# A change to a kernel

A Trainium2 kernel in Tile for eight cores. Each change is traced through the code before it is run; then its result is given, and at the end why.

## The inputs

From the reference program:

~~~python
D_MODEL = 1024
BATCH = 1
SEQ = 2048
DEPTH = 1
GRID_W = 64
CTX_LEN = 256
HEAD_DIM = 64
ATT_W = D_MODEL // 2
NA_HEADS = ATT_W // HEAD_DIM
NA_ROWS_MAX = 8
NA_COLS = 16
NA_QCOLS = 16
SG_W = D_MODEL // 4
SG_GROUPS = 4
SG_CHUNK = 128
CV_W = D_MODEL // 4
CV_GROUPS = 4
CV_KERNEL = 31
MIX_W = ATT_W + SG_W + CV_W
N_IN = 3 * ATT_W + 2 * SG_W + 2 * CV_W
D_FF = 256 * ((8 * D_MODEL // 3 + 255) // 256)
FFN_KERNEL = 3
EPS = 1e-6
NEG_INF = -1e30
kernel_name = "hybrid_natten_gmlp_conformer_dit"
_drawn_inputs = setup_float32
def setup_float32(seed: int = 0) -> dict:
    key = jax.random.key(0)
    ks = jax.random.split(key, 24)
    D = D_MODEL
    def n(k, shape, s):
        return jax.random.normal(k, shape, jnp.float32) * s
    return {
        "x": n(ks[0], (BATCH, SEQ, D), 1.0),
        "c": n(ks[1], (BATCH, D), 1.0),
        "ctx": n(ks[2], (BATCH, CTX_LEN, D), 1.0),
        "c_ctx": n(ks[3], (D,), 1.0),
        "ada_w": n(ks[4], (DEPTH, D, 6 * D), 0.5 * D ** -0.5),
        "ada_b": n(ks[5], (DEPTH, 6 * D), 0.02),
        "norm1_g": 1.0 + n(ks[6], (DEPTH, D), 0.05),
        "w_in": n(ks[7], (DEPTH, D, N_IN), D ** -0.5),
        "na_rpb": n(ks[8], (DEPTH, NA_HEADS, 2 * NA_ROWS_MAX - 1, 2 * NA_COLS - 1), 0.5),
        "sg_norm_g": 1.0 + n(ks[9], (DEPTH, SG_W), 0.05),
        "sg_norm_b": n(ks[10], (DEPTH, SG_W), 0.02),
        "sg_w": n(ks[11], (DEPTH, SG_GROUPS, SG_CHUNK, SG_CHUNK), SG_CHUNK ** -0.5),
        "sg_b": 1.0 + n(ks[12], (DEPTH, SG_GROUPS, SG_CHUNK), 0.1),
        "cv_w": n(ks[13], (DEPTH, CV_KERNEL, CV_W), CV_KERNEL ** -0.5),
        "cv_b": n(ks[14], (DEPTH, CV_W), 0.02),
        "cv_norm_g": 1.0 + n(ks[15], (DEPTH, CV_W), 0.05),
        "cv_norm_b": n(ks[16], (DEPTH, CV_W), 0.02),
        "w_out": n(ks[17], (DEPTH, MIX_W, D), MIX_W ** -0.5),
        "norm2_g": 1.0 + n(ks[18], (DEPTH, D), 0.05),
        "ffn_w_up": n(ks[19], (DEPTH, D, 2 * D_FF), D ** -0.5),
        "ffn_conv_w": n(ks[20], (DEPTH, FFN_KERNEL, D_FF), FFN_KERNEL ** -0.5),
        "ffn_conv_b": n(ks[21], (DEPTH, D_FF), 0.02),
        "ffn_w_down": n(ks[22], (DEPTH, D_FF, D), D_FF ** -0.5),
        "final_norm_g": 1.0 + n(ks[23], (D,), 0.05),
    }
def setup_float32(seed=0):
    import zlib
    import numpy as np
    out = dict(_drawn_inputs(seed))
    spreads = {}
    factors = {'ctx': 3.263,
     'norm1_g': 4.757,
     'na_rpb': 7.868,
     'sg_norm_g': 8.0,
     'sg_norm_b': 22.964,
     'sg_b': 5.053,
     'cv_b': 48.034,
     'cv_norm_g': 51.378,
     'cv_norm_b': 174.631,
     'norm2_g': 3.609,
     'ffn_conv_b': 26.999}
    for name, (base, spread) in spreads.items():
        noise = np.random.default_rng([zlib.crc32(name.encode()), seed]).standard_normal(out[name].shape)
        drawn = base * np.exp(spread * noise) if base else spread * noise
        out[name] = __import__('jax').numpy.asarray(drawn.astype(out[name].dtype))
    for name, factor in factors.items():
        out[name] = (out[name] * factor).astype(out[name].dtype)
    return out
def setup_inputs():
    return {k: jnp.asarray(v).astype(jnp.bfloat16) for k, v in setup_float32(0).items()}
~~~

## The kernel

This version passes the check below. Parts that the changes do not touch are left out, as marked.

~~~python
import contextlib
import numpy as np
import ml_dtypes
import concourse.bass as bass
import concourse.tile as tile
from concourse import mybir
from concourse.libnrt import (
    PhysicalAddress,
    get_dma_mask_from_physical,
    logical_to_physical_core_id,
)
F32 = mybir.dt.float32
BF = mybir.dt.bfloat16
ACT = mybir.ActivationFunctionType
ALU = mybir.AluOpType
AX = mybir.AxisListType
ALL = ("core_a", "core_b", "hbm")
NC8 = [list(range(8))]
HS = 664
def input_shard_spec():
    return {
        "ctx": (None, ALL, None),
    }
# ... lines 24 to 36 left out
def _edge_table():
    e = np.ones((8, 128, 2), np.float32)
    e[0, :, 0] = 0.0
    e[7, :, 1] = 0.0
    return e
def _peer(arm, r):
    base = arm.logical - arm.logical % 8
    ph = logical_to_physical_core_id(base + r, arm.node_id_4, trn_type="TRN2")
    return PhysicalAddress.from_phys(ph, node_id=arm.node_id_4), get_dma_mask_from_physical(
        arm.pa.phys, ph
    )
def _pick(mask, n):
    es = [e for e in range(16) if mask >> e & 1][:n]
    assert len(es) == n, (hex(mask), n)
    return sum(1 << e for e in es)
def _two_masks(m1, m2):
    if bin(m1).count("1") <= bin(m2).count("1"):
        a = _pick(m1, 8)
        b = _pick(m2 & ~a, 8)
    else:
        b = _pick(m2, 8)
        a = _pick(m1 & ~b, 8)
    return a, b
def kernel(tc, ins, outs):
    nc = tc.nc
# ... lines 62 to 64 left out
    ENG = mybir.EngineType
# ... lines 66 to 68 left out
    tab_d = nc.dram_tensor("rpb_tab", [32 * (8 * HS + 1)], BF)
    vd = nc.dram_tensor("v_rows", [768, 520], BF)
    outbuf = nc.dram_tensor("outbuf", [8, 256, 1024], BF)
    es = contextlib.ExitStack()
    with es:
        es.enter_context(tc.manual_schedule(engines={ENG.Pool, ENG.SP}))
        cp = es.enter_context(tc.sbuf_pool(name="const", bufs=1))
        AR = es.enter_context(tc.sbuf_pool(name="arena", bufs=1))
        tp = es.enter_context(tc.sbuf_pool(name="tmp", bufs=2))
        class Region:
            def __init__(self, base, size):
                self.cur, self.end = base, base + size
            def tile(self, shape, dt=BF, name="t"):
                n = int(np.prod(shape[1:])) * mybir.dt.size(dt)
                n = (n + 31) // 32 * 32
                off = self.cur
                self.cur += n
                assert self.cur <= self.end, (name, self.cur, self.end)
                return AR.tile(shape, dt, name=name, offset=off)
        def tmp(n=256, dt=F32):
            return tp.tile([128, 288], F32, tag="f", name="ftmp", bufs=6)[:, 0:n]
        K = 1024
        w_in = Region(0, 40 * K).tile([128, 8, 2560], BF, name="w_in")
        w_out = Region(40 * K, 16 * K).tile([128, 8, 1024], BF, name="w_out")
        diag = Region(64 * K, 16 * K).tile([128, 62, 128], BF, name="diag")
        ada2 = Region(80 * K, 8 * K).tile([128, 8, 512], BF, name="ada2")
        EA = Region(88 * K, 20 * K)
        A = Region(109 * K, 40 * K)
        mod_a1 = cp.tile([128, 8, 4], F32, name="mod_a1")
        mod_a2 = cp.tile([128, 8, 4], F32, name="mod_a2")
        kvc = cp.tile([128, 8, 8, 32], BF, name="kvc")
        kall = cp.tile([128, 3, 4, 256], BF, name="kall")
        eprev = cp.tile([128, 8], BF, name="eprev")
        enext = cp.tile([128, 8], BF, name="enext")
# ... lines 103 to 114 left out
        rowsc = cp.tile([16, 128], BF, name="rowsc")
        rows0 = cp.tile([64, 128], BF, name="rows0")
        ident = cp.tile([128, 128], BF, name="ident")
        act.dma_start(out=rowsc[0:8], in_=ins["c"][0].rearrange("(a b) -> a b", b=128))
        act.dma_start(out=rowsc[8:16], in_=ins["c_ctx"][:].rearrange("(a b) -> a b", b=128))
        act.dma_start(out=ident[:], in_=ident_d[:, :])
        xs = EA.tile([128, 2, 1024], BF, name="xs")
        xh = EA.tile([64, 1024], BF, name="xh")
        ada1 = EA.tile([128, 8, 256], BF, name="ada1")
        ada_src = ins["ada_w"][0].rearrange("(k p) c -> p k c", p=128)
        def load_x(j):
            sp.dma_start(out=xs[:, j, :], in_=x2d[bass.ds(spid * 256 + 128 * j, 128), :])
        def load_ada1(k):
            sp.dma_start(out=ada1[:, k : k + 4], in_=ada_src[:, k : k + 4, bass.ds(spid * 256, 256)])
# ... lines 129 to 138 left out
        rows2 = cp.tile([62, 128], BF, name="rows2")
        sp.dma_start(out=rows2[:], in_=ins["cv_w"][0].rearrange("k (a b) -> (k a) b", b=128))
        tb = A.tile([8, HS], BF, name="tb")
# ... lines 142 to 146 left out
        def load_win(lo):
            for k in range(8):
                sp.dma_start(out=w_in[:, k, lo : lo + 512], in_=win_src[:, k, lo : lo + 512])
# ... lines 150 to 156 left out
        mask = A.tile([128, 2, 480], BF, name="mask")
# ... lines 158 to 161 left out
        biash = [A.tile([128, 8, 736], BF, name=f"bias{i}") for i in range(2)]
        def load_bias(half):
            for rq in range(4):
                off = 32 + (3 - rq) * 40 + (7 if half else 15)
                sp.dma_start(
                    out=biash[half][
                        rq * 32 : rq * 32 + 32, :, half * 256 : half * 256 + 480
                    ],
                    in_=bass.AP(tab_d, off, [[8 * HS, 32], [HS, 8], [1, 480]]),
                )
# ... lines 172 to 174 left out
        rows1 = cp.tile([102, 128], BF, name="rows1")
# ... lines 176 to 183 left out
        sgw = A.tile([128, 4, 128], BF, name="sgw")
        sp.dma_start(out=sgw[:], in_=ins["sg_w"][0].rearrange("g p q -> p g q"))
        sng = A.tile([128, 256], BF, name="sng")
        snb = A.tile([128, 256], BF, name="snb")
        sp.dma_start(out=sng[:], in_=ins["sg_norm_g"][0:1, :].partition_broadcast(128))
        sp.dma_start(out=snb[:], in_=ins["sg_norm_b"][0:1, :].partition_broadcast(128))
        edge = cp.tile([128, 2], F32, name="edge")
        sp.dma_start(out=edge[:], in_=edge_d[bass.ds(spid, 1), :, :].rearrange("o p c -> (o p) c"))
        eps = cp.tile([128, 1], F32, name="eps")
        dve.memset(eps[:], 1e-6)
        junk = cp.tile([128, 1], F32, name="junk")
        act.activation(junk[:], eps[:], ACT.Tanh)
        ones = cp.tile([128, 128], BF, name="ones")
        dve.memset(ones[:], 1.0)
        bd = cp.tile([128, 128], BF, name="bd")
        dve.memset(bd[:], 0.0)
        dve.memset(bd[0:64, 0:64], 1.0 / 64)
        dve.memset(bd[64:128, 64:128], 1.0 / 64)
        nhalf = cp.tile([128, 1], F32, name="nhalf")
        dve.memset(nhalf[:], -0.5)
        onesf = cp.tile([128, 128], F32, name="onesf")
        dve.memset(onesf[:], 1.0)
        bd2 = cp.tile([128, 2], BF, name="bd2")
        dve.memset(bd2[:], 0.0)
        dve.memset(bd2[0:64, 0:1], 1.0 / 64)
        dve.memset(bd2[64:128, 1:2], 1.0 / 64)
        ss = cp.tile([128, 3], F32, name="ss")
        dve.memset(ss[:], 1.0)
        p1 = es.enter_context(contextlib.ExitStack())
        ps = p1.enter_context(tc.psum_pool(name="ps1", bufs=8))
        def mm_tile(shape, dt=F32, name="mm"):
            return ps.tile(shape, dt, tag="a", name=name, bufs=8)
        colsc = cp.tile([128, 16], F32, name="colsc")
        p0 = mm_tile([128, 16], BF)
        pe.transpose(p0[:], rowsc[:], ident[0:16, 0:16])
        dve.tensor_copy(out=colsc[:], in_=p0[:])
        th = cp.tile([128, 16], F32, name="th")
        act.activation(th[:], colsc[:], ACT.Tanh, scale=0.5)
        dve.scalar_tensor_tensor(
            out=th[:], in0=th[:], scalar=1.0, in1=colsc[:], op0=ALU.add, op1=ALU.mult
        )
        cs = cp.tile([128, 8, 2], BF, name="cs")
        dve.tensor_scalar(
            out=cs[:].rearrange("p k s -> p s k"),
            in0=th[:].rearrange("p (s k) -> p s k", s=2),
            scalar1=0.5, scalar2=None, op0=ALU.mult,
        )
        pm = mm_tile([128, 4])
        for i in range(2):
            for k in range(8):
# ... lines 234 to 237 left out
        mm1 = cp.tile([128, 4], F32, name="mm1")
        dve.tensor_copy(out=mm1[:], in_=pm[:])
        identf = cp.tile([128, 128], F32, name="identf")
        dve.tensor_copy(out=identf[:], in_=ident[:])
        xsq = EA.tile([128, 1024], BF, name="xsq")
        xsq2 = EA.tile([128, 1024], BF, name="xsq2")
        act.activation(xsq[:], xs[:, 0, :], ACT.Square, accum_out=ss[:, 0:1])
        dve.tensor_tensor_reduce(
            out=xsq2[:], in0=xs[:, 1, :], in1=xs[:, 1, :], scale=1.0, scalar=0.0, op0=ALU.mult,
            op1=ALU.add, accum_out=ss[:, 1:2],
        )
        act.activation(xsq[0:64, :], xh[:], ACT.Square, accum_out=ss[0:64, 2:3])
        dve.tensor_scalar(
            out=ss[:], in0=ss[:], scalar1=1.0 / 1024, scalar2=1e-6, op0=ALU.mult, op1=ALU.add
        )
        rs1 = cp.tile([128, 3], F32, name="rs1")
        qz = cp.tile([128, 8, 256], BF, name="qz")
# ... lines 255 to 262 left out
        xT = cp.tile([128, 8, 320], BF, name="xT")
# ... lines 264 to 286 left out
        RSb = EA.tile([128, 320], BF, name="RSb")
        act.copy(RSb[:], prs[:])
        xnT = EA.tile([128, 8, 320], BF, name="xnT")
# ... lines 290 to 294 left out
        cols0 = cp.tile([128, 64], F32, name="cols0")
# ... lines 296 to 298 left out
        cols2 = cp.tile([128, 62], F32, name="cols2")
# ... lines 300 to 302 left out
        mod1 = cp.tile([128, 16, 2], F32, name="mod1")
# ... lines 304 to 307 left out
        A1 = cp.tile([128, 8, 2], F32, name="A1")
# ... lines 309 to 313 left out
        hT = A.tile([128, 8, 320], BF, name="hT")
        for k in range(8):
# ... lines 316 to 319 left out
            if k % 4 == 3:
                act.activation(
                    hT[:, k, 0:288], xnT[:, k, 0:288], ACT.Identity, bias=mod1[:, k, 0:1],
                    scale=A1[:, k, 0:1],
                )
            else:
                dve.tensor_scalar(
                    out=hT[:, k, 0:288], in0=xnT[:, k, 0:288], scalar1=A1[:, k, 0:1],
                    scalar2=mod1[:, k, 0:1], op0=ALU.mult, op1=ALU.add,
                )
        def winmm(p, col, lo, hi):
            for k in range(8):
                pe.matmul(
                    p, lhsT=w_in[:, k, col : col + 128], rhs=hT[:, k, lo:hi],
                    start=(k == 0), stop=(k == 7),
                )
        kvc_m = A.tile([128, 8, 32], BF, name="kvc_m")
        pc = mm_tile([128, 8, 32])
        for t in range(8):
            winmm(pc[:, t, :], 512 + t * 128, 288, 320)
# ... lines 340 to 344 left out
        vown = cp.tile([128, 2, 520], BF, name="vown")
        dve.memset(vown[:], 1.0)
        for t in range(4):
            p = mm_tile([128, 256])
            winmm(p[:], 512 + t * 128, 0, 256)
            if t % 2 == 0:
                dve.tensor_copy(out=kall[:, 1, t, :], in_=p[:])
            else:
                act.copy(kall[:, 1, t, :], p[:])
        for j in range(2):
            p = mm_tile([128, 512])
            for k in range(8):
                pe.matmul(
# ... lines 358 to 360 left out
            o_ = vown[:, j, :].rearrange("p (h e) -> p h e", e=65)
            i_ = p[:].rearrange("p (h e) -> p h e", e=64)
            dve.tensor_copy(out=o_[:, 0:4, 0:64], in_=i_[:, 0:4])
            act.copy(o_[:, 4:8, 0:64], i_[:, 4:8])
        for i in range(62):
            dve.tensor_scalar(
                out=diag[:, i, :], in0=ident[:], scalar1=cols2[:, i : i + 1], scalar2=None,
                op0=ALU.mult,
            )
        def neighbours(sem, to_prev, to_next):
            for arm in tc.SwitchCoreId([ENG.Pool], n=256):
                r = arm.logical % 8
                pp, m1 = _peer(arm, (r + 7) % 8)
                pn, m2 = _peer(arm, (r + 1) % 8)
                a, b = _two_masks(m1, m2)
                trs = []
                for m, pa_, lst in ((a, pp, to_prev), (b, pn, to_next)):
                    for src, dst in lst:
                        sub = _pick(m, 8 // len(lst))
                        m &= ~sub
                        trs.append(
                            bass.RemoteDMATransfer(
                                dma_engine_mask=sub, srcs=[src],
                                dsts=[bass.Dst(dst, rid=pa_.rid, pnc=pa_.pnc, write_sem=sem.sem)],
                            )
                        )
                cc.remote_dma_fused(trs)
        def vdv(i):
            return vd[256 * i : 256 * i + 256, :].rearrange("(j p) f -> p j f", p=128)
        EB = Region(88 * K, 21 * K)
        PTs = [EB.tile([128, 6, 128], BF, name=f"PT{i}") for i in range(3)]
        Pb = [EB.tile([128, 744], BF, name=f"P{i}") for i in range(3)]
        vL = [EB.tile([128, 4, 520], BF, name=f"vL{i}") for i in range(2)]
        for pb in Pb:
            pool.memset(pb[:, 736:744], 0.0)
        sp.dma_start(out=vdv(1), in_=vown[:])
# ... lines 397 to 403 left out
        def load_v(half):
            for g in range(4):
                sp.dma_start(
                    out=vL[half][0:120, g, :],
                    in_=bass.AP(
                        vd, (192 * g + 24 * half) * 520, [[64 * 520, 3], [520, 40], [1, 520]]
                    ),
                )
# ... lines 412 to 418 left out
        sgb = A.tile([128, 2, 128], BF, name="sgb")
# ... lines 420 to 430 left out
        def load_up(i):
            w = Region(up_off[i] * K, 8 * K).tile([128, 2, 8, 256], BF, name=f"w_up{i}")
            for s in (1, 0):
                for k in range(0, 8, 2):
                    sp.dma_start(
                        out=w[:, s, k : k + 2],
                        in_=up_src[:, k : k + 2, s * 2816 + i * 256 : s * 2816 + i * 256 + 256],
                    )
            w_up[i] = w
# ... lines 440 to 454 left out
        vc = cp.tile([128, 2, 520], BF, name="vc")
        dve.memset(vc[:], 1.0)
        kc_v = kvc[:].rearrange("p t r c -> p t (r c)")
        uT = A.tile([128, 2, 256], BF, name="uT")
        for t in range(2):
            p = mm_tile([128, 256])
            winmm(p[:], 1536 + t * 128, 0, 256)
            act.activation(uT[:, t, :], p[:], ACT.Gelu_apprx_tanh)
        vn = A.tile([128, 2, 256], BF, name="vn")
        for j in range(2):
            p = mm_tile([128, 256])
            for k in range(8):
                pe.matmul(
# ... lines 468 to 472 left out
            st = tp.tile([128, 6], F32, name="st", bufs=2)
            dve.bn_stats(st[:], gv)
            ag = tp.tile([128, 2], F32, name="ag", bufs=2)
            dve.bn_aggr(ag[:], st[:])
            dve.tensor_scalar(
                out=ag[:, 1:2], in0=ag[:, 1:2], scalar1=1e-6, scalar2=None, op0=ALU.add
            )
            rv = tp.tile([128, 1], F32, name="rv", bufs=2)
            pool.tensor_tensor(out=rv[:], in0=ag[:, 1:2], in1=nhalf[:], op=ALU.pow)
            gb = tp.tile([128, 256], BF, name="gb", bufs=2)
            dve.tensor_scalar(
                out=gb[:], in0=gv, scalar1=ag[:, 0:1], scalar2=rv[:], op0=ALU.subtract,
                op1=ALU.mult,
            )
            dve.tensor_tensor(out=gb[:], in0=gb[:], in1=sng[:], op=ALU.mult)
            dve.tensor_tensor(out=vn[:, j, :], in0=gb[:], in1=snb[:], op=ALU.add)
        for half in range(2):
            pv_ = mm_tile([128, 4, 128], BF)
            for t in range(4):
                pe.transpose(pv_[:, t, :], kc_v[:, 4 + t, half * 128 : half * 128 + 128], ident[:])
            dve.tensor_copy(
                out=vc[:, half, :].rearrange("p (h e) -> p h e", e=65)[:, :, 0:64],
                in_=pv_[:].rearrange("p t (s e) -> p (t s) e", e=64),
            )
        cols1 = cp.tile([128, 102], F32, name="cols1")
        p1_ = mm_tile([128, 102], BF)
        pe.transpose(p1_[:], rows1[:], ident[0:102, 0:102])
        dve.tensor_copy(out=cols1[:], in_=p1_[:])
        wsT = A.tile([128, 4, 128], BF, name="wsT")
        p3 = mm_tile([128, 4, 128], BF)
        for g in range(4):
            pe.transpose(p3[:, g, :], sgw[:, g, :], ident[:])
        dve.tensor_copy(out=wsT[:], in_=p3[:])
        hc = A.tile([128, 2, 288], BF, name="hc")
        fs = {}
        def f_gate(t):
            pg = mm_tile([128, 288])
            winmm(pg[:], 2304 + t * 128, 0, 288)
            sg_ = tmp(288)
            act.activation(sg_, pg[:], ACT.Tanh, scale=0.5)
            fs["sg"] = sg_
        def f_a(t):
            pa = mm_tile([128, 288])
            winmm(pa[:], 2048 + t * 128, 0, 288)
            sg_ = fs["sg"]
            for lo, hi, o in ((0, 256, 16), (256, 272, 0), (272, 288, 272)):
                dve.scalar_tensor_tensor(
                    out=hc[:, t, o : o + hi - lo], in0=sg_[:, lo:hi], scalar=1.0, in1=pa[:, lo:hi],
                    op0=ALU.add, op1=ALU.mult,
                )
            dve.tensor_scalar(
                out=hc[:, t, 0:16], in0=hc[:, t, 0:16], scalar1=edge[:, 0:1], scalar2=None,
                op0=ALU.mult,
            )
            dve.tensor_scalar(
                out=hc[:, t, 272:288], in0=hc[:, t, 272:288], scalar1=edge[:, 1:2], scalar2=None,
                op0=ALU.mult,
            )
        def f_mod2():
            pm2 = mm_tile([128, 4])
            for i in range(4):
                for k in range(8):
# ... lines 535 to 538 left out
            mm2 = cp.tile([128, 4], F32, name="mm2")
# ... lines 540 to 549 left out
        p2x = es.enter_context(contextlib.ExitStack())
        ps2 = p2x.enter_context(tc.psum_pool(name="ps2", bufs=1, reuse_waits="tile"))
        mixT = cp.tile([128, 8, 256], BF, name="mixT")
        def fill_tile(shape, dt=F32, name="fl"):
            return ps2.tile(shape, dt, tag="a", name=name, bufs=2)
        st_ = {}
        def unit_a(n):
            half, h = n // 8, n % 8
            c0 = 24 * half
            lo, cx, s0_ = (512, 256, 256) if half else (32, 512, 32)
            t = h // 2
            S = ps2.tile([128, 1024], F32, tag="S", name="S", bufs=2)
            lhs = qz[:, h, half * 128 : half * 128 + 128]
            for i in range(3):
                pe.matmul(
                    S[:, lo + 160 * i : lo + 160 * i + 160], lhsT=lhs,
                    rhs=kall[:, i, t, :].rearrange("p (r c) -> p r c", c=64)[:, :, c0 : c0 + 40],
                    start=True, stop=True,
                )
            pe.matmul(S[:, cx : cx + 256], lhsT=lhs, rhs=kc_v[:, t, :], start=True, stop=True)
            mn = tp.tile([128, 1], F32, name="mn", bufs=4)
            dve.tensor_tensor_reduce(
                out=S[:, s0_ : s0_ + 736], in0=S[:, s0_ : s0_ + 736],
                in1=biash[half][:, h, :], scale=1.0,
                scalar=3e38, op0=ALU.add, op1=ALU.min, accum_out=mn[:],
            )
            P = Pb[n % 3]
            act.activation(P[:, 0:736], S[:, s0_ : s0_ + 736], ACT.Exp, bias=mn[:], scale=-1.0)
            st_[n] = P
        def unit_b(n):
            P = st_.pop(n)
            half = n // 8
            l0, x0 = (256, 0) if half else (0, 480)
            pT = ps2.tile([128, 6, 128], BF, tag="pT", name="pT", bufs=1)
            for i in range(6):
                o = l0 + 120 * i if i < 4 else x0 + 128 * (i - 4)
                pe.transpose(pT[:, i, :], P[:, o : o + 128], ident[:])
            PT = PTs[n % 3]
            if n % 4 == 2:
                act.copy(PT[:], pT[:])
            else:
                dve.tensor_copy(out=PT[:], in_=pT[:])
            st_[n] = PT
        def unit_c(n):
            half, h = n // 8, n % 8
            if h % 4 == 0:
                st_["oq"] = ps2.tile([128, 4, 65], F32, tag="oq", name="oq", bufs=1)
            oq = st_["oq"]
            PT = st_.pop(n)
            for i in range(6):
                kk = 120 if i < 4 else 128
                vt = vL[half][0:120, i] if i < 4 else vc[:, i - 4]
                pe.matmul(
                    oq[:, h % 4, :], lhsT=PT[0:kk, i, :], rhs=vt[:, h * 65 : h * 65 + 65],
                    start=(i == 0), stop=(i == 5),
                )
            if h % 4 == 3:
                att = tp.tile([128, 4, 64], BF, name="att", bufs=2)
                rc = tp.tile([128, 4], F32, name="rc", bufs=2)
                dve.reciprocal(rc[:], oq[:, :, 64])
                dve.tensor_tensor(
                    out=att[:], in0=oq[:, :, 0:64],
                    in1=rc[:].unsqueeze(2).broadcast_to([128, 4, 64]), op=ALU.mult,
                )
                st_["att"] = att
        def unit_d(n):
            half, h = n // 8, n % 8
            att = st_.pop("att")
            pA = fill_tile([128, 2, 128], BF, name="pA")
            for i in range(2):
                pe.transpose(
                    pA[:, i, :], att[:, 2 * i : 2 * i + 2, :].rearrange("p h e -> p (h e)"), ident[:]
                )
            t0_ = h // 4 * 2
            act.copy(
                mixT[:, t0_ : t0_ + 2, :].rearrange("p t (r c) -> p t r c", c=64)[
                    :, :, :, half * 32 : half * 32 + 32
                ],
                pA[:].rearrange("p t (r c) -> p t r c", c=32),
            )
        yc = EB.tile([128, 2, 256], F32, name="yc")
        ycb = EB.tile([128, 2, 256], BF, name="ycb")
        def f_conv(t, part):
            if part == 0:
                fs["cv"] = fill_tile([128, 256])
            p = fs["cv"]
            for i in range(part * 4, min(31, part * 4 + 4)):
                pe.matmul(
                    p[:], lhsT=diag[:, 2 * i + t, :], rhs=hc[:, t, 1 + i : 257 + i],
                    start=(i == 0), stop=(i == 30),
                )
            if part < 7:
                return None
            def ev():
                act.activation(yc[:, t, :], p[:], ACT.Identity, bias=cols1[:, t : t + 1])
                dve.tensor_scalar(
                    out=ycb[:, t, :], in0=p[:], scalar1=cols1[:, t : t + 1], scalar2=None, op0=ALU.add
                )
            return ev
        def f_sgu(t):
            p = fill_tile([128, 2, 128])
            for j in range(2):
                for g in range(2):
                    pe.matmul(
                        p[g * 64 : g * 64 + 64, j, :],
                        lhsT=vn[:, j, (2 * t + g) * 64 : (2 * t + g) * 64 + 64],
                        rhs=wsT[:, 2 * t + g, :], start=True, stop=True,
                    )
            def ev():
                mx = tmp()
                dve.tensor_tensor(
                    out=mx.rearrange("p (a b) -> p a b", a=2), in0=p[:],
                    in1=sgb[:, t, :].unsqueeze(1).broadcast_to([128, 2, 128]), op=ALU.add,
                )
                pool.tensor_tensor(out=mixT[:, 4 + t, :], in0=mx, in1=uT[:, t, :], op=ALU.mult)
            return ev
        rsx = Region(109 * K, K).tile([128, 2, 4, 64], BF, name="rsx")
        tt = A.tile([128, 2, 256], BF, name="tt")
        vr = cp.tile([128, 2, 4], F32, name="vr")
        def f_gln1(t):
            p = fill_tile([128, 256])
            pe.matmul(p[:], lhsT=bd[:], rhs=ycb[:, t, :], start=True, stop=True)
            def ev():
                dve.tensor_tensor(out=yc[:, t, :], in0=yc[:, t, :], in1=p[:], op=ALU.subtract)
                def ev2():
                    act.activation(ycb[:, t, :], yc[:, t, :], ACT.Square)
                return ev2
            return ev
        def f_gln2(t):
            p = fill_tile([128, 2, 2])
            for j in range(2):
                pe.matmul(
                    p[:, j, :], lhsT=ycb[:, t, j * 128 : j * 128 + 128], rhs=bd2[:], start=True,
                    stop=True,
                )
            def ev():
                dve.tensor_scalar(
                    out=vr[:, t, :], in0=p[:].rearrange("p a b -> p (a b)"), scalar1=1e-6,
                    scalar2=None, op0=ALU.add,
                )
                pool.tensor_tensor(
                    out=vr[:, t, :], in0=vr[:, t, :], in1=nhalf[:].broadcast_to([128, 4]), op=ALU.pow
                )
                pool.tensor_copy(
                    out=rsx[:, t], in_=vr[:, t, :].unsqueeze(2).broadcast_to([128, 4, 64])
                )
            return ev
        def f_gln3(t):
            p = fill_tile([128, 2, 128])
            rv_ = rsx[:, t].rearrange("p (a g) e -> p a (g e)", g=2)
            for a in range(2):
                pe.matmul(p[:, a, :], lhsT=rv_[:, a, :], rhs=ident[:], start=True, stop=True)
            def ev():
                dve.tensor_tensor(
                    out=yc[:, t, :], in0=yc[:, t, :], in1=p[:].rearrange("p a c -> p (a c)"),
                    op=ALU.mult,
                )
                pool.tensor_scalar(
                    out=yc[:, t, :], in0=yc[:, t, :], scalar1=cvh[:, t : 1 + t],
                    scalar2=cvh[:, 2 + t : 3 + t], op0=ALU.mult, op1=ALU.add,
                )
                return ev2
            def ev2():
                return ev3
            def ev3():
                act.activation(tt[:, t, :], yc[:, t, :], ACT.Tanh)
                return ev4
            def ev4():
                dve.scalar_tensor_tensor(
                    out=mixT[:, 6 + t, :], in0=tt[:, t, :], scalar=1.0, in1=yc[:, t, :], op0=ALU.add,
                    op1=ALU.mult,
                )
            return ev
        Breg = Region(88 * K, 61 * K)
        mod2 = cp.tile([128, 32], F32, name="mod2")
        A2 = cp.tile([128, 8], F32, name="A2")
        x1T = Region(149 * K, 8 * K).tile([128, 8, 256], F32, name="x1T")
        sq2 = Region(157 * K, 4 * K).tile([128, 8, 256], BF, name="sq2")
        cvh = cp.tile([128, 4], F32, name="cvh")
        dve.tensor_scalar(out=cvh[:], in0=cols1[:, 2:6], scalar1=0.5, scalar2=None, op0=ALU.mult)
        def f_mod2b():
            dve.tensor_tensor(
                out=mod2[:], in0=mod_a2[:].rearrange("p r c -> p (r c)"), in1=cols0[:, 16:48],
                op=ALU.add,
            )
            dve.scalar_tensor_tensor(
                out=A2[:], in0=mod2[:, 16:24], scalar=1.0, in1=cols0[:, 56:64], op0=ALU.add,
                op1=ALU.mult,
            )
        def hv(ap, half):
            return ap.rearrange("p (r a c) -> p a r c", a=2, c=32)[:, half]
        def hc_(ap):
            return ap.rearrange("p (r c) -> p r c", c=32)
        def wout(half, t, alloc):
            p = alloc([128, 128], name="W")
            for n, k in enumerate((4, 5, 6, 7, 0, 1, 2, 3)):
                pe.matmul(
                    p[:], lhsT=w_out[:, k, t * 128 : t * 128 + 128], rhs=hv(mixT[:, k, :], half),
                    start=(n == 0), stop=(n == 7),
                )
            def ev():
                dve.scalar_tensor_tensor(
                    out=hv(x1T[:, t, :], half), in0=hc_(p[:]), scalar=mod2[:, t : t + 1],
                    in1=hv(xT[:, t, 0:256], half), op0=ALU.mult, op1=ALU.add,
                )
                return ev2
            def ev2():
                act.activation(
                    hc_(sq2[:, t, half * 128 : half * 128 + 128]), hv(x1T[:, t, :], half), ACT.Square
                )
            return ev
        h2 = Region(161 * K, 5 * K).tile([128, 8, 258], BF, name="h2")
        def norm2_a(half, alloc):
            p = alloc([128, 1], name="N2")
            for t in range(8):
                pe.matmul(
                    p[:], lhsT=sq2[:, t, half * 128 : half * 128 + 128], rhs=ones[:, 0:1],
                    start=(t == 0), stop=(t == 7),
                )
            v2 = tp.tile([128, 1], F32, name="v2", bufs=2)
            dve.tensor_scalar(
                out=v2[:], in0=p[:], scalar1=1.0 / 1024, scalar2=1e-6, op0=ALU.mult, op1=ALU.add
            )
            pool.tensor_tensor(out=v2[:], in0=v2[:], in1=nhalf[:], op=ALU.pow)
            fs["v2"] = v2
        def norm2_b(half, alloc):
            dg = tmp(128)
            dve.tensor_scalar(out=dg, in0=identf[:], scalar1=fs["v2"][:], scalar2=None, op0=ALU.mult)
            rs2 = alloc([128, 128], name="R2")
            pe.matmul(rs2[:], lhsT=onesf[:], rhs=dg, start=True, stop=True)
            return lambda t: norm2_t(half, rs2, t)
        def norm2_t(half, rs2, t):
            ht = tmp(128)
            dve.scalar_tensor_tensor(
                out=hc_(ht), in0=hv(x1T[:, t, :], half), scalar=A2[:, t : t + 1], in1=hc_(rs2[:]),
                op0=ALU.mult, op1=ALU.mult,
            )
            act.activation(
                hv(h2[:, t, 1:257], half), hc_(ht), ACT.Identity, bias=mod2[:, 8 + t : 9 + t]
            )
        for h in range(8):
            pool.tensor_tensor(
                out=biash[1][:, h, 256:736], in0=biash[1][:, h, 256:736], in1=mask[:, 1], op=ALU.add
            )
        fill = [lambda c=c: f_conv(0, c) for c in range(8)]
        fill += [
            lambda: f_conv(1, 0), lambda: f_conv(1, 1), lambda: f_gln1(0), lambda: f_conv(1, 2),
            lambda: f_conv(1, 3), lambda: f_conv(1, 4), lambda: f_gln2(0), lambda: f_conv(1, 5),
            lambda: f_conv(1, 6), lambda: f_conv(1, 7), lambda: f_sgu(0), lambda: f_gln3(0),
            lambda: f_gln1(1), lambda: f_sgu(1), lambda: f_mod2b(), lambda: f_gln2(1),
            lambda: None, lambda: None, lambda: None, lambda: f_gln3(1), lambda: None, lambda: None,
            lambda: None, lambda: None,
        ] + [lambda t=t: wout(0, t, fill_tile) for t in range(8)]
        fill = iter(fill)
        pend = []
        def nf():
            g = next(fill, None)
            new = []
            if g is not None:
                new.append(g())
            for e in pend:
                new.append(e())
            pend[:] = [e for e in new if e is not None]
        mtx = tc.manual_schedule(engines={ENG.PE, ENG.DVE, ENG.Activation, ENG.Pool, ENG.SP})
        mtx.__enter__()
        unit_a(0)
        unit_a(1)
        for n in range(17):
            if n < 14:
                unit_a(n + 2)
            nf()
            if n < 16:
                unit_b(n)
            if n % 4 == 1 and n > 1:
                unit_d(n - 2)
            nf()
            if n:
                unit_c(n - 1)
        nf()
        unit_d(15)
        while pend:
            nf()
        rest = list(fill)
        assert not rest
        p2x.close()
        for i in range(1, 9):
            load_up(i)
        hff = Breg.tile([128, 22, 256], BF, name="hff")
        dn_src = ins["ffn_w_down"][0].rearrange("(f p) c -> p f c", p=128)
        w_dn = {}
        def load_dn(i, reg):
            w = reg.tile([128, 2, 1024], BF, name=f"w_dn{i}")
            for f in range(2):
                sp.dma_start(out=w[:, f, :], in_=dn_src[:, 2 * i + f, :])
            w_dn[i] = w
        for i in range(11):
            load_dn(i, Breg)
        p3x = es.enter_context(contextlib.ExitStack())
        ps3 = p3x.enter_context(tc.psum_pool(name="ps3", bufs=8, reuse_waits="tile"))
        def pb_tile(shape, dt=F32, name="pb"):
            return ps3.tile(shape, dt, tag="a", name=name, bufs=8)
        NU = 8
        Us = {}
        def up_half(half, f0, f1):
            for f in range(f0, f1):
                if f % 2 == 0 and half == 0:
                    Us[f // 2] = pb_tile([128, 2, 256], name="U2")
                p = Us[f // 2]
                for k in range(8):
                    pe.matmul(
                        hv(p[:, f % 2, :], half),
                        lhsT=w_up[f // 2][:, 1, k, (f % 2) * 128 : (f % 2) * 128 + 128],
                        rhs=hv(h2[:, k, 1:257], half), start=(k == 0), stop=(k == 7),
                    )
        for t in range(8):
            fill = iter([lambda: wout(1, t, pb_tile)])
            nf()
            if t == 0:
                norm2_a(0, pb_tile)
# ... lines 869 to 872 left out
        fill = iter([])
# ... lines 874 to 886 left out
        esrc = cp.tile([128, 2, 8], BF, name="esrc")
        dve.tensor_copy(out=esrc[:, 0, :], in_=h2[:, :, 1])
        dve.tensor_copy(out=esrc[:, 1, :], in_=h2[:, :, 256])
        neighbours(s_e, [(esrc[:, 0, :], enext[:])], [(esrc[:, 1, :], eprev[:])])
        cc.wait_inc(s_e, 16, acquire=[eprev[:], enext[:]])
# ... lines 892 to 894 left out
        dve.tensor_scalar(
            out=h2[:, :, 0], in0=eprev[:], scalar1=edge[:, 0:1], scalar2=None, op0=ALU.mult
        )
        dve.tensor_scalar(
            out=h2[:, :, 257], in0=enext[:], scalar1=edge[:, 1:2], scalar2=None, op0=ALU.mult
        )
        for f in range(22):
            w = w_up[f // 2]
            cw = (f % 2) * 128
            if f < NU:
                U = Us[f // 2][:, f % 2, :]
            else:
                Ut = pb_tile([128, 256], name="U")
                U = Ut[:]
                for k in range(8):
                    pe.matmul(
                        U, lhsT=w[:, 1, k, cw : cw + 128], rhs=h2[:, k, 1:257], start=(k == 0),
                        stop=(k == 7),
                    )
            G = pb_tile([128, 258], name="G")
            for k in range(8):
                pe.matmul(
                    G[:], lhsT=w[:, 0, k, cw : cw + 128], rhs=h2[:, k, :], start=(k == 0),
                    stop=(k == 7),
                )
            t0 = tmp()
            act.activation(
                t0, G[:, 0:256], ACT.Identity, scale=cols1[:, 28 + f : 29 + f],
                bias=cols1[:, 6 + f : 7 + f],
            )
            for kk in (1, 2):
                dve.scalar_tensor_tensor(
                    out=t0, in0=G[:, kk : kk + 256],
                    scalar=cols1[:, 28 + 22 * kk + f : 29 + 22 * kk + f], in1=t0, op0=ALU.mult,
                    op1=ALU.add,
                )
            s0 = tmp()
            act.activation(s0, t0, ACT.Silu)
            dve.tensor_tensor(out=hff[:, f, :], in0=U, in1=s0, op=ALU.mult)
        act.activation(junk[:], hff[:, 21, 0:1], ACT.Square)
        act.activation(junk[:], junk[:], ACT.Sqrt)
        RS = Region(157 * K, 4 * K)
        so = [s_o0, s_o1, s_o2]
        for q, (o, n) in enumerate(((0, 128), (128, 64), (192, 64))):
            pss = pb_tile([128, 1], name="pss")
            pt = pb_tile([128, 1024], BF, name="ptr")
            Ds = {}
            def down(t, lo, hi):
                if lo == 0:
                    Ds[t] = pb_tile([128, 128], name="D")
                for f in range(lo, hi):
                    pe.matmul(
                        Ds[t][:, 0:n], lhsT=w_dn[f // 2][:, f % 2, t * 128 : t * 128 + 128],
                        rhs=hff[:, f, o : o + n], start=(f == 0), stop=(f == 21),
                    )
            def post_a(t):
                x2 = tmp(n)
                dve.scalar_tensor_tensor(
                    out=x2, in0=Ds[t][:, 0:n], scalar=mod2[:, 24 + t : 25 + t],
                    in1=x1T[:, t, o : o + n], op0=ALU.mult, op1=ALU.add,
                )
                sqo = tp.tile([128, 128], BF, name="sqo", bufs=3)
                act.activation(sqo[:, 0:n], x2, ACT.Square)
                xg = tp.tile([128, 128], BF, name="xg", bufs=3)
                dve.tensor_scalar(
                    out=xg[:, 0:n], in0=x2, scalar1=cols1[:, 94 + t : 95 + t], scalar2=None,
                    op0=ALU.mult,
                )
                Ds[t] = (sqo, xg)
            def post_b(t):
                sqo, xg = Ds.pop(t)
                pe.transpose(pt[0:n, t * 128 : t * 128 + 128], xg[:, 0:n], ident[:])
                pe.matmul(
                    pss[0:n, :], lhsT=sqo[:, 0:n], rhs=ones[:, 0:1], start=(t == 0), stop=(t == 7)
                )
# ... lines 970 to 972 left out
            for t in range(8):
                down(t, 20 if q == 0 and t < 3 else 0, 22)
                post_a(t)
                if t:
                    post_b(t - 1)
            post_b(7)
            rso = tp.tile([128, 1], F32, name="rso", bufs=2)
            act.activation(rso[0:n], pss[0:n], ACT.Sqrt, bias=eps[0:n], scale=1.0 / 1024)
            dve.reciprocal(rso[0:n], rso[0:n])
            ob = RS.tile([128, 1024], BF, name="ob") if q < 2 else Region(4 * K, 2 * K).tile([128, 1024], BF, name="ob2")
# ... lines 983 to 1015 left out
~~~

## The check

Each version is built for the chip and then run in the instruction-level simulator with its race detector on. The run must end, and the outputs must be finite and agree with the reference within bounds. A version can fail by a data race, a semaphore race, a deadlock, NaN or inf, wrong values, a read of memory that it has not written, or a refusal by the build. The simulator fills memory that was never written with NaN and refuses most reads of bytes that still belong to an earlier tile. Tile gives a tile its slot at its first write; tiles of one tag take their slots in the order in which the code first writes them, while other ready work may be reordered; a deadlock over slots is found when the kernel is built.

## Change 1, to the kernel above

~~~diff
--- before.py
+++ after.py
@@ -93,7 +93,7 @@
         diag = Region(64 * K, 16 * K).tile([128, 62, 128], BF, name="diag")
         ada2 = Region(80 * K, 8 * K).tile([128, 8, 512], BF, name="ada2")
         EA = Region(88 * K, 20 * K)
-        A = Region(109 * K, 40 * K)
+        A = Region(108 * K, 40 * K)
         mod_a1 = cp.tile([128, 8, 4], F32, name="mod_a1")
         mod_a2 = cp.tile([128, 8, 4], F32, name="mod_a2")
         kvc = cp.tile([128, 8, 8, 32], BF, name="kvc")
@@ -199,6 +199,8 @@
         dve.memset(bd[:], 0.0)
         dve.memset(bd[0:64, 0:64], 1.0 / 64)
         dve.memset(bd[64:128, 64:128], 1.0 / 64)
+        cen = cp.tile([128, 128], BF, name="cen")
+        dve.tensor_tensor(out=cen[:], in0=ident[:], in1=bd[:], op=ALU.subtract)
         nhalf = cp.tile([128, 1], F32, name="nhalf")
         dve.memset(nhalf[:], -0.5)
         onesf = cp.tile([128, 128], F32, name="onesf")
@@ -364,7 +366,7 @@
             act.copy(o_[:, 4:8, 0:64], i_[:, 4:8])
         for i in range(62):
             dve.tensor_scalar(
-                out=diag[:, i, :], in0=ident[:], scalar1=cols2[:, i : i + 1], scalar2=None,
+                out=diag[:, i, :], in0=cen[:], scalar1=cols2[:, i : i + 1], scalar2=None,
                 op0=ALU.mult,
             )
         def neighbours(sem, to_prev, to_next):
@@ -387,7 +389,7 @@
                 cc.remote_dma_fused(trs)
         def vdv(i):
             return vd[256 * i : 256 * i + 256, :].rearrange("(j p) f -> p j f", p=128)
-        EB = Region(88 * K, 21 * K)
+        EB = Region(88 * K, 20 * K)
         PTs = [EB.tile([128, 6, 128], BF, name=f"PT{i}") for i in range(3)]
         Pb = [EB.tile([128, 744], BF, name=f"P{i}") for i in range(3)]
         vL = [EB.tile([128, 4, 520], BF, name=f"vL{i}") for i in range(2)]
@@ -498,6 +500,12 @@
         p1_ = mm_tile([128, 102], BF)
         pe.transpose(p1_[:], rows1[:], ident[0:102, 0:102])
         dve.tensor_copy(out=cols1[:], in_=p1_[:])
+        cvb = cp.tile([128, 2], BF, name="cvb")
+        dve.tensor_copy(out=cvb[:], in_=cols1[:, 0:2])
+        pcb = mm_tile([128, 2])
+        pe.matmul(pcb[:], lhsT=cen[:], rhs=cvb[:], start=True, stop=True)
+        cvc = cp.tile([128, 2], F32, name="cvc")
+        dve.tensor_copy(out=cvc[:], in_=pcb[:])
         wsT = A.tile([128, 4, 128], BF, name="wsT")
         p3 = mm_tile([128, 4, 128], BF)
         for g in range(4):
@@ -573,6 +581,11 @@
                 in1=biash[half][:, h, :], scale=1.0,
                 scalar=3e38, op0=ALU.add, op1=ALU.min, accum_out=mn[:],
             )
+            st_[n] = (S, mn)
+        def unit_e(n):
+            half = n // 8
+            s0_ = 256 if half else 32
+            S, mn = st_.pop(n)
             P = Pb[n % 3]
             act.activation(P[:, 0:736], S[:, s0_ : s0_ + 736], ACT.Exp, bias=mn[:], scale=-1.0)
             st_[n] = P
@@ -615,7 +628,7 @@
         def unit_d(n):
             half, h = n // 8, n % 8
             att = st_.pop("att")
-            pA = fill_tile([128, 2, 128], BF, name="pA")
+            pA = ps2.tile([128, 6, 128], BF, tag="pT", name="pA", bufs=1)[:, 0:2, :]
             for i in range(2):
                 pe.transpose(
                     pA[:, i, :], att[:, 2 * i : 2 * i + 2, :].rearrange("p h e -> p (h e)"), ident[:]
@@ -625,10 +638,10 @@
                 mixT[:, t0_ : t0_ + 2, :].rearrange("p t (r c) -> p t r c", c=64)[
                     :, :, :, half * 32 : half * 32 + 32
                 ],
-                pA[:].rearrange("p t (r c) -> p t r c", c=32),
+                pA.rearrange("p t (r c) -> p t r c", c=32),
             )
         yc = EB.tile([128, 2, 256], F32, name="yc")
-        ycb = EB.tile([128, 2, 256], BF, name="ycb")
+        ycb = Region(108 * K, K).tile([128, 2, 256], BF, name="ycb")
         def f_conv(t, part):
             if part == 0:
                 fs["cv"] = fill_tile([128, 256])
@@ -641,10 +654,8 @@
             if part < 7:
                 return None
             def ev():
-                act.activation(yc[:, t, :], p[:], ACT.Identity, bias=cols1[:, t : t + 1])
-                dve.tensor_scalar(
-                    out=ycb[:, t, :], in0=p[:], scalar1=cols1[:, t : t + 1], scalar2=None, op0=ALU.add
-                )
+                act.activation(ycb[:, t, :], p[:], ACT.Square, bias=cvc[:, t : t + 1])
+                act.activation(yc[:, t, :], p[:], ACT.Identity, bias=cvc[:, t : t + 1])
             return ev
         def f_sgu(t):
             p = fill_tile([128, 2, 128])
@@ -663,18 +674,9 @@
                 )
                 pool.tensor_tensor(out=mixT[:, 4 + t, :], in0=mx, in1=uT[:, t, :], op=ALU.mult)
             return ev
-        rsx = Region(109 * K, K).tile([128, 2, 4, 64], BF, name="rsx")
-        tt = A.tile([128, 2, 256], BF, name="tt")
+        rsx = A.tile([128, 2, 4, 64], BF, name="rsx")
+        tt = ycb
         vr = cp.tile([128, 2, 4], F32, name="vr")
-        def f_gln1(t):
-            p = fill_tile([128, 256])
-            pe.matmul(p[:], lhsT=bd[:], rhs=ycb[:, t, :], start=True, stop=True)
-            def ev():
-                dve.tensor_tensor(out=yc[:, t, :], in0=yc[:, t, :], in1=p[:], op=ALU.subtract)
-                def ev2():
-                    act.activation(ycb[:, t, :], yc[:, t, :], ACT.Square)
-                return ev2
-            return ev
         def f_gln2(t):
             p = fill_tile([128, 2, 2])
             for j in range(2):
@@ -720,11 +722,11 @@
                     op1=ALU.mult,
                 )
             return ev
-        Breg = Region(88 * K, 61 * K)
+        Breg = Region(88 * K, 60 * K)
         mod2 = cp.tile([128, 32], F32, name="mod2")
         A2 = cp.tile([128, 8], F32, name="A2")
-        x1T = Region(149 * K, 8 * K).tile([128, 8, 256], F32, name="x1T")
-        sq2 = Region(157 * K, 4 * K).tile([128, 8, 256], BF, name="sq2")
+        x1T = Region(148 * K, 8 * K).tile([128, 8, 256], F32, name="x1T")
+        sq2 = Region(156 * K, 4 * K).tile([128, 8, 256], BF, name="sq2")
         cvh = cp.tile([128, 4], F32, name="cvh")
         dve.tensor_scalar(out=cvh[:], in0=cols1[:, 2:6], scalar1=0.5, scalar2=None, op0=ALU.mult)
         def f_mod2b():
@@ -758,7 +760,7 @@
                     hc_(sq2[:, t, half * 128 : half * 128 + 128]), hv(x1T[:, t, :], half), ACT.Square
                 )
             return ev
-        h2 = Region(161 * K, 5 * K).tile([128, 8, 258], BF, name="h2")
+        h2 = Region(160 * K, 5 * K).tile([128, 8, 258], BF, name="h2")
         def norm2_a(half, alloc):
             p = alloc([128, 1], name="N2")
             for t in range(8):
@@ -792,13 +794,12 @@
                 out=biash[1][:, h, 256:736], in0=biash[1][:, h, 256:736], in1=mask[:, 1], op=ALU.add
             )
         fill = [lambda c=c: f_conv(0, c) for c in range(8)]
+        fill += [lambda c=c: f_conv(1, c) for c in range(3)]
         fill += [
-            lambda: f_conv(1, 0), lambda: f_conv(1, 1), lambda: f_gln1(0), lambda: f_conv(1, 2),
-            lambda: f_conv(1, 3), lambda: f_conv(1, 4), lambda: f_gln2(0), lambda: f_conv(1, 5),
-            lambda: f_conv(1, 6), lambda: f_conv(1, 7), lambda: f_sgu(0), lambda: f_gln3(0),
-            lambda: f_gln1(1), lambda: f_sgu(1), lambda: f_mod2b(), lambda: f_gln2(1),
-            lambda: None, lambda: None, lambda: None, lambda: f_gln3(1), lambda: None, lambda: None,
-            lambda: None, lambda: None,
+            lambda: f_gln2(0), lambda: f_conv(1, 3), lambda: f_conv(1, 4), lambda: f_conv(1, 5),
+            lambda: f_gln3(0), lambda: f_conv(1, 6), lambda: f_conv(1, 7), lambda: f_sgu(0),
+            lambda: f_gln2(1), lambda: f_sgu(1), lambda: f_mod2b(), lambda: f_gln3(1),
+            lambda: None, lambda: None, lambda: None, lambda: None, lambda: None,
         ] + [lambda t=t: wout(0, t, fill_tile) for t in range(8)]
         fill = iter(fill)
         pend = []
@@ -812,16 +813,21 @@
             pend[:] = [e for e in new if e is not None]
         mtx = tc.manual_schedule(engines={ENG.PE, ENG.DVE, ENG.Activation, ENG.Pool, ENG.SP})
         mtx.__enter__()
-        unit_a(0)
-        unit_a(1)
+        for n in range(2):
+            unit_a(n)
+            unit_e(n)
+        nf()
+        nf()
         for n in range(17):
             if n < 14:
                 unit_a(n + 2)
+            if n % 4 == 2 and n > 2:
+                unit_d(n - 3)
             nf()
             if n < 16:
                 unit_b(n)
-            if n % 4 == 1 and n > 1:
-                unit_d(n - 2)
+            if n < 14:
+                unit_e(n + 2)
             nf()
             if n:
                 unit_c(n - 1)
@@ -933,7 +939,7 @@
             dve.tensor_tensor(out=hff[:, f, :], in0=U, in1=s0, op=ALU.mult)
         act.activation(junk[:], hff[:, 21, 0:1], ACT.Square)
         act.activation(junk[:], junk[:], ACT.Sqrt)
-        RS = Region(157 * K, 4 * K)
+        RS = Region(156 * K, 4 * K)
         so = [s_o0, s_o1, s_o2]
         for q, (o, n) in enumerate(((0, 128), (128, 64), (192, 64))):
             pss = pb_tile([128, 1], name="pss")
~~~

### Trace

1. The hunks, in the diff's order.
- `A` moves to 108K, keeping 40K.
- `cen` is a new const tile [128,128] BF, written by DVE.
- `diag` is built from `cen` instead of `ident`.
- `EB` shrinks from 21K to 20K.
- `cvb`, `pcb` (ps1 tag "a") and `cvc` are new.
- `unit_a` is split, and the exponential becomes `unit_e`.
- `pA` moves from tag "a" to tag "pT".
- `ycb` moves to 108K. The `f_conv` eviction becomes two ACT instructions.
- `rsx` goes into `A`, `tt = ycb`, and `f_gln1` is removed.
- `Breg` becomes 60K; `x1T`, `sq2`, `h2` and `RS` move down 1K.
- The fill list and the main loop are reordered.

2. Space, in bytes. `EB` holds PTs 3·1536 = 4608, Pb 3·1504 = 4512 (1488 rounded up to 32), vL 2·4160 = 8320 and yc 2048. The sum is 19488, within 20480. Adding `ycb` would give 20512, which explains its move. `EA` ends at 108K and is unchanged. The printed `A` tiles are tb 1344, mask 1920, bias 23552, sgw 1024, sng and snb 1024, hT 5120, kvc_m 512, sgb 512, uT 1024, vn 1024, wsT 1024, hc 1152 and rsx 1024. They sum to 40256 of 40960. `rsx` replaces `tt` byte for byte, so the total holds.

3. High regions. `A` ends at 148K, x1T takes 148–156K, sq2 156–160K and h2 160–165K (8·258·2 = 4128 bytes). `Breg` needs 11264 + 11·4096 = 56320 of 61440. The two `ob` tiles take 4096 of RS. The values of `up_off` are not printed, but h2's region ends 1K lower than before, so nothing above it is newly touched. The const pool grows by about 320 bytes, and its total cannot be formed.

4. What lies under `ycb` at 108K? The first `A` tile is `tb = A.tile([8, HS], ...)`, 1344 bytes, and `ycb` covers the first 1024 of them. `mask` starts at 108K+1344, so it is clear. The lines using `tb` are left out. No printed line names `tb` after that point, and the first `ycb` write, in the conv eviction, is traced far later. The allocator orders the overlay behind the release of `tb`.

5. Is `cen` right and legal? `dve.tensor_tensor(out=cen[:], in0=ident[:], in1=bd[:], op=ALU.subtract)` follows all three bd memsets and the ident DMA. Both inputs are SBUF tiles starting at partition 0, so the Trainium skill's VectorE rule on differing start quadrants is not met. Its values, 63/64 and -1/64, are exact in bf16.

6. Does the weight fold compute a centred convolution? The matmul gives out[m] = Σp cen[p,m]·w[p]·hc[p]. This is the convolution at m minus the mean over its 64-channel block. A 128-channel tile holds two groups of 64, and `bd` has exactly those blocks. The index `2 * i + t` is unchanged. Off-diagonal products are power-of-two scalings and exact; the diagonal rounds 63/64·w at about 2^-9, comparable with the bf16 rounding of `hc`. Against that, the old bf16 rounding before the mean and before the square disappears. A wrong value does not follow.

7. Bias. `cvb` copies cols1[:, 0:2] after cols1 is written. `pcb` = cenᵀ·cvb is one start/stop matmul of N=2 with bf16 operands into PSUM, and DVE evicts it to `cvc`. ACT reads `cvc[:, t : t + 1]` as an fp32 [128,1] pointer bias. So yc is the centred conv plus centred bias, and ycb is its square. That is what f_gln1 left in the two tiles, so removing it drops no needed value. f_gln2 then averages the squares with bd2.

8. Fill timing by hand. Two nf calls precede the loop, trip n makes calls 3+2n and 4+2n, and one more follows before `unit_d(15)`: 37 calls by then. The fills number 11 + 12 + 5 + 8 = 36, so `assert not rest` holds. The indices are:
- conv0: 1–8; conv1: 9–11, 13–15, 17–18
- gln2(0): 12; gln3(0): 16; sgu0: 19; gln2(1): 20; sgu1: 21
- mod2b: 22; gln3(1): 23; wout: 29–36

9. Tag "a", two slots, engines in program order: can an open conv block a slot? cv0 opens at 1 and is evicted at 9; cv1 opens at 9 in the other slot. gln2(0) at 12 takes cv0's slot and is evicted at 13. gln3(0) at 16 reuses that slot and is evicted at 17. sgu0 at 19 reuses it again, traced before cv1's eviction in the same call. It needs only gln3(0)'s released slot, not cv1's, provided slots come from a free list. The language does allocate from a free pool, so no rotation forces it onto cv1. gln2(1) at 20 takes cv1's slot, evicted at 19. sgu1 at 21 takes sgu0's, evicted at 20; gln3(1) at 23 has both free. Each wout is evicted one call later. No cycle appears.

10. Aliasing of `tt` and `ycb`. ycb[:,0] is written at 9 and last read as squares by PE at 12; the Tanh overwrites it at 19 and it is read at 20. ycb[:,1] is written at 19 and read at 20; its Tanh comes at 26 and the read at 27. No square is needed after its overwrite, and these are tracked accesses of one tile. rsx[:,0] is written at 13 and read at 16; rsx[:,1] is written at 21 and read at 23.

11. unit_a/unit_e. First trips: a(0), e(0), a(1), e(1), then a(2) in trip 0 needs S of unit 0, whose exponential is already traced. Middle trip n=6: a(8) needs S of unit 6, whose e(6) ran in trip 4. Last: a(15) and e(15) both occur in trip 13, before b(15). `st_.pop(n)` finds (S, mn), then P, then PT, in that order. P uses Pb[(n+2)%3] = Pb[(n-1)%3], last read by b(n-1) in the previous trip. `mn` has four buffers, enough for two live units.

12. `pA` in tag "pT", one slot. Trips 6, 10 and 14 run d(3), d(7) and d(11) before b(n). The pT of b(n-1) was copied out in trip n-1, so the transposes can start. The ACT copy of pA precedes anything on ACT that needs b(n), so b(n) waits on it without a loop. att is set in trips 4, 8, 12 and 16 and popped in 6, 10, 14 and after the loop, so no att is overwritten. `pA[:, i, :]` and `pA.rearrange` act on an access pattern. Banks: S 4, pT 1, oq 1, "a" 2, which makes 8.

13. Does wout(0, t), first in trip 13 at index 29, read complete mixT? Tiles 0–3 of half 0 come from d(3) and d(7), trips 6 and 10. Tiles 4 and 5 come from the sgu evictions at 20 and 22; tile 6 at 20, tile 7 at 27. mod2 at 22 precedes the first use at 30. d(15) after the loop precedes every wout(1, t). All are written first.

14. Two ACT readers of the same conv PSUM tile sit on one engine, and cv1's accumulation has its own bank. The Trainium skill makes two engines on one bank × quadrant a collision; here the ACT reads follow the PE's stop and the next PE write waits for the tile's release.

15. Weighing. No fault was found. The riskiest new access is `ycb` laid over `tb` and reused as `tt`; it closes on `tb` having no printed access after its setup, and on gln2 reading each half before `act.activation(tt[:, t, :], ...)`. Residual risk lies in unprinted absolute offsets and in the coarser diagonal. The forecast is a pass.

Verdict before the run: it passes the check (chance of passing: 87 in 100).

### Result

The version passed the check.

## Why change 1 passed

A near version read memory that it had not written, or went out of bounds:

~~~text
concourse.bass_interp.WorkerFailure: Worker process crashed during simulation: 3 (exit code 1), 4 (exit code 1), 6 (exit code 1)
Worker 3 raised RuntimeError: Attempt to read data for sbuf tensor mixT_1099 (id: 94) accessed memory that's uninitialized
(The other workers' errors are in this exception's `raised`, and on stderr.)
~~~

From that version to this one:

~~~diff
--- before.py
+++ after.py
@@ -799,6 +799,6 @@
             lambda: f_gln2(0), lambda: f_conv(1, 3), lambda: f_conv(1, 4), lambda: f_conv(1, 5),
             lambda: f_gln3(0), lambda: f_conv(1, 6), lambda: f_conv(1, 7), lambda: f_sgu(0),
-            lambda: f_sgu(1), lambda: f_gln2(1), lambda: f_mod2b(), lambda: f_gln3(1),
-            lambda: None,
+            lambda: f_gln2(1), lambda: f_sgu(1), lambda: f_mod2b(), lambda: f_gln3(1),
+            lambda: None, lambda: None, lambda: None, lambda: None, lambda: None,
         ] + [lambda t=t: wout(0, t, fill_tile) for t in range(8)]
         fill = iter(fill)
~~~

The risk is a read of `mixT` before it is written. In `nf()`, `new.append(g())` runs before the loop over `pend`, and each stage returned there waits for the next call. `f_gln3(1)` is fill 23, so `ev`, `ev2`, `ev3` and `ev4` run in calls 24, 25, 26 and 27. Only `ev4` writes `mixT[:, 6 + t, :]`, here tile 7. `wout` reads all eight tiles: `for n, k in enumerate((4, 5, 6, 7, 0, 1, 2, 3))`.

With five `lambda: None`, the first `wout(0, t)` is fill 11 + 12 + 5 + 1 = 29, two calls after the write. In the near version one `lambda: None` put it at 25. The outputs for t = 0, 1 and 2 (calls 25, 26, 27) were then traced before `ev4`; call 27 counts because the fill comes before the pending stage. The message names `mixT` as uninitialised but no slice. Tile 7 is likely, since the other tiles' half 0 was written before call 25.

The swap of `f_sgu(1)` and `f_gln2(1)` leaves `f_gln3(1)` at 23. From the code: Tile orders accesses as they are written, so it cannot make a read wait for a write traced after it. The message shows the result.

The trace in hindsight. The forecast was right. Step 13 decided it, with the call numbers of steps 8 and 10: tile 7 written at 27, first `wout` at 29. Step 6 is false in one clause: the old `ACT.Square` read `yc`, an F32 tile, so only the bf16 rounding before the mean disappears, and none stood before the square; the forecast does not turn on it. Step 15 named `ycb` over `tb` as the riskiest access; the near version's run points to the `mixT` read that step 13 had already closed.

Step 4 rested on left-out lines for `tb`, step 3 on unprinted `up_off`, and step 9 on slots coming "from a free list". The pass settles these for the build and the simulator: no slot deadlock, no refused stale read, values within bounds. It settles nothing about the chip (not run).

To carry over. When a list of delayed fill stages is shortened or reordered, count the call in which each producer's last stage writes and the call of its first reader; with this `nf()`, a reader that is the fill of the same call is traced before the write.
